# A change to a kernel

A Trainium2 kernel in raw Bass. Each change is traced through the code before it is run; then its result is given, and at the end why.

## The inputs

From the reference program:

~~~python
D_MODEL = 1024
BATCH = 1
SEQ = 256
DEPTH = 2
CHUNK = 64
EPS = 1e-6
ROPE_BASE = 10000.0
RET_HEADS = 4
RET_DIM = 128
RET_VDIM = 128
ATT_HEADS = 8
ATT_DIM = 64
ATT_LEFT_CHUNKS = 8
REL_CLIP = 128
REL_SIZE = CHUNK - 1 + REL_CLIP + 1
SB_HEADS = 16
SB_DIM = 64
SB_BLOCK = 128
N_EXPERTS = 16
N_GROUPS = 4
TOP_K = 2
D_EXPERT = 512
N_EVEN = (DEPTH + 1) // 2
N_ODD = DEPTH // 2
RET_W = RET_HEADS * RET_DIM
RET_VW = RET_HEADS * RET_VDIM
ATT_W = ATT_HEADS * ATT_DIM
EVEN_IN = 2 * RET_W + 2 * RET_VW + 3 * ATT_W
EVEN_MIX = RET_VW + ATT_W
EVEN_SPLITS = (RET_W, 2 * RET_W, 2 * RET_W + RET_VW, 2 * RET_W + 2 * RET_VW,
               2 * RET_W + 2 * RET_VW + ATT_W, 2 * RET_W + 2 * RET_VW + 2 * ATT_W)
SB_W = SB_HEADS * SB_DIM
ODD_IN = 3 * SB_W
HEAD_DIM = 64
ROPE_DIM = HEAD_DIM // 4
ROPE_THETA = 500000.0
Q_BLOCK = 128
FOX_HEADS = D_MODEL // (2 * HEAD_DIM)
NSA_HEADS = D_MODEL // (2 * HEAD_DIM)
NSA_KV_GROUPS = 2
NSA_HPG = NSA_HEADS // NSA_KV_GROUPS
def setup_inputs(seed=0):
    out = dict(first_inputs(seed))
    for name, value in second_inputs(seed + 1).items():
        if name != "x":
            out[name + "_2"] = value
    return out
def setup_inputs(seed=0):
    import zlib
    import numpy as np
    out = dict(_drawn_inputs(seed))
    spreads = {}
    factors = {'att_q_norm_g': 8.0,
     'att_k_norm_g': 3.837,
     'ev_cmp_pos_k_2': 29.431,
     'ev_cmp_pos_v_2': 4.089,
     'od_lambda_2': 8.0,
     'od_subln_g_2': 64.0,
     'att_rel_bias': 3.241}
    for name, (base, spread) in spreads.items():
        noise = np.random.default_rng([zlib.crc32(name.encode()), seed]).standard_normal(out[name].shape)
        drawn = base * np.exp(spread * noise) if base else spread * noise
        out[name] = __import__('jax').numpy.asarray(drawn.astype(out[name].dtype))
    for name, factor in factors.items():
        out[name] = (out[name] * factor).astype(out[name].dtype)
    return out
~~~

## The kernel

This version passes the check below. Parts that the changes do not touch are left out, as marked.

~~~python
import concourse.bass as bass
from concourse import mybir
from contextlib import ExitStack
import numpy as np
F32 = mybir.dt.float32
F32R = mybir.dt.float32r
I32 = mybir.dt.int32
ALU = mybir.AluOpType
ACT = mybir.ActivationFunctionType
AX = mybir.AxisListType
S, D = 256, 1024
TB = S // 128
KD = D // 128
CHUNK = 64
RET_HEADS, RET_DIM = 4, 128
ATT_HEADS = 8
HD = 64
EXPERTS, GROUPS, PER_GROUP, D_EXP = 16, 4, 4, 512
D_FF = 2816
EVEN_IN, ODD_IN, EV_IN, OD_IN = 3584, 3072, 2848, 3072
# ... lines 21 to 23 left out
RING = 3
TILE = 2048
SPLITS = 3
# ... lines 27 to 29 left out
FFN_STEPS = D_FF // FFN_STEP
PASSES = GROUPS
# ... lines 32 to 34 left out
MEM_ORDER = [("k", 0), ("v", 0), ("v", 1), ("k", 1)]
EVEN_ORDER = [0, 1, 4, 5, 2, 6, 3]
PASS_TILES = 6 * PER_GROUP
EV_ORDER = [3, 4, 5, 0, 1, 2]
class Count:
    def __init__(self, sem, at=0):
        self.sem, self.at, self.n = sem, at, 0
    def up(self):
        self.n += 1
        return self.sem, 1
    def now(self):
        return self.sem, self.at + self.n
class Plan:
    def __init__(self):
        self.tiles, self.chunks, self.turns, self.splits = [], [], {}, []
# ... lines 50 to 54 left out
    def tile(self, user="pe", split=True):
# ... lines 56 to 59 left out
            t["order"] = self.pe_tiles
# ... lines 61 to 78 left out
        self.chunks.append(dict(q=len(self.chunks), tile=tile, ready=ready, evac=evac, done=self.evac[evac]))
        return len(self.chunks) - 1
    def turn(self, name, items):
        self.turns[name] = (self.n_turns, items)
        self.n_turns += items
def make_plan():
    p = Plan()
    st = {"ada": [], "mem": []}
# ... lines 87 to 97 left out
    def ada(count):
        for _ in range(count):
            j = len(st["ada"])
            st["ada"].append(p.tiles_of(2, user="sum" if j in SUMMED else "ada"))
# ... lines 102 to 104 left out
    def mem():
        st["mem"].append(p.tile(user="mem"))
# ... lines 107 to 117 left out
    for l in range(2):
        p.turn(f"mem{l}", KD)
    p.turn("a0h1", KD)
    for j in range(7):
        group("even_in", "act")
        ada(ADA_EVEN.count(j))
    ada(ADA_A0)
    for j in range(2):
# ... lines 126 to 132 stand in the diff
        group("odd_in", "act", then=mem if j == 1 else lambda: None)
        ada(1 <= j <= ADA_ODD)
# ... lines 135 to 141 stand in the diff
            st["cmp"] = p.tiles_of(2, split=False)
        group("ev_in", "act", min(512, EV_IN - 512 * j))
    p.turn("b0sparse", 8)
    p.turn("b0forget", 8)
    proj("ev_out", D, "dve")
    mem()
# ... lines 148 to 159 left out
def build(nc, a, out):
    plan, st = make_plan()
    tiles, chunks, turns = plan.tiles, plan.chunks, plan.turns
    ctx = ExitStack()
    with ctx:
# ... lines 165 to 176 left out
        X = sb("x_state", [128, TB, D])
        NB = sb("normed", [128, TB, D])
        PR = sb("projected", [128, TB * EVEN_IN])
        QK = sb("qk_features", [128, 16, S])
        AUX = sb("aux", [128, 3072])
# ... lines 182 to 186 left out
        CS = sb("constants", [128, a["consts"].shape[1]])
        GM = sb("feature_gains", [128, 12, KD])
        MOD = sb("modulation", [128, 2, 48])
        SCL = sb("gain_times_scale", [128, 4, KD])
# ... lines 191 to 195 left out
        RW = sb("router_w", [128, KD, EXPERTS])
        RB = sb("router_b", [128, EXPERTS])
        SCR = sb("scratch", [128, 8, 384])
        ST = sb("small", [128, 320])
        VAR = sb("variance", [128, 32])
        ROOT = sb("root", [128, 32])
        RSD = sb("reciprocal_root", [128, 32])
        SS = sb("square_sums", [128, 8])
        PART = sb("partial_variance", [128, 4])
        EPS_ = sb("epsilon", [128, 1])
# ... lines 206 to 219 left out
        ident, ones = CS[:, 0:128], CS[:, 256:384]
        before = CS[:, 128:256]
        strict = CS[:, 128:512]
        upto = CS[:, 512:640]
        after = CS[:, 640:768]
# ... lines 225 to 236 left out
        bias = AUX[:, :].rearrange("p (h n) -> p h n", h=ATT_HEADS)
        HT = QK[:, 0:8, :]
# ... lines 239 to 246 left out
        PS = ctx.enter_context(nc.psum_tensor("banks", [128, 8, 512], F32))
        B = [PS[:, i, :] for i in range(8)]
# ... lines 249 to 254 left out
        high_ready, split_ready = sem("weights_high_ready"), sem("weights_split")
# ... lines 256 to 260 left out
        copied = {"act": sem("chunk_taken_by_act"), "dve": sem("chunk_taken_by_dve")}
        ada_used, ada_copied, ada_summed = sem("ada_weights_used"), sem("ada_strips_copied"), sem("ada_summed")
        mem_used, mem_taken = sem("mem_weights_used"), sem("mem_keys_values_taken")
        mod_ready = sem("mod_in_psum")
        mod_taken = sem("mod_taken")
        c_loaded = sem("c_and_a_chunk_loaded")
        turned = sem("transposed")
        turn_taken = [sem("transposed_taken_by_act"), sem("transposed_taken_by_dve")]
# ... lines 269 to 272 left out
        vec_done, act_done = sem("vec_done"), sem("act_done")
        squares = sem("squares_summed")
        var_ready, root_ready, normed = sem("variance_ready"), sem("root_ready"), sem("normed")
        x_ready, consts_made = sem("x_ready"), sem("constants_made")
# ... lines 277 to 296 left out
        scales_ready, gains_loaded, b1_mixed = sem("scales_ready"), sem("gains_loaded"), sem("b1_mixed")
        ask_act, told_act = sem("asked_of_act"), sem("done_by_act")
        plan_ready = sem("routing_ready")
        router_ready = sem("router_products")
# ... lines 301 to 305 left out
        NAMES = ["silu", "hidden", "turned", "turned_high", "turned_split", "y_high", "y_taken", "scattered", "multiplied", "added",
                 "used"]
        moe = {n: sem("moe_" + n) for n in NAMES[:-1]}
# ... lines 309 to 323 left out
        rows_high, rows_by_vector = sem("token_rows_high"), sem("token_rows_by_vector")
        PRR, SCRR, AUXR, NBR = [rounded(name, n) for name, n in (("projected", 5632), ("scratch", 3072), ("aux", 3072),
                                                                 ("normed", TB * D))]
        YH = PRR[:, 0:4096]
        YL = [SCRR[:, 0:2048], AUXR[:, 0:2048]]
        NH = [SCRR[:, 2048:3072], AUXR[:, 2048:3072]]
        NL = [NBR[:, tb * D:(tb + 1) * D] for tb in range(TB)]
        CHOSEN = PRR[:, 4096:4352].rearrange("p (t n) -> p t n", t=TB)
        SEL = CHOSEN.bitcast(F32)
# ... lines 333 to 338 stand in the diff
        FUS = [PR[:, 1536 + 256 * i:1792 + 256 * i] for i in range(2)]
        HHL = PARTS[:, 0:4096].rearrange("p (i k n) -> p k i n", i=2, k=KD)
        FHH, FHL = PARTS[:, 4096:4608], PARTS[:, 4608:5120]
        def slot(n):
            return W[:, n % RING, :]
# ... lines 344 to 352 left out
            s = tiles[n]["split"]
            return [ap.rearrange("p (k n) -> p k n", k=k) for ap in (high(s), low(s))]
        HIGH_AHEAD, LOW_AHEAD = {"a0": (4, 5), "b0": ()}, {"a0": (4, 6), "b0": ()}
        PASS_ORDER = [("g", 0), ("u", 0), ("g", 1), ("u", 1), ("d", 0), ("g", 2), ("u", 2), ("d", 1),
# ... lines 357 to 382 left out
        class Pairs:
# ... lines 384 to 398 left out
            def item(self, i, P):
                name = self.name
                kind, p, b = name[:2], i, 0
# ... lines 402 to 476 left out
        def _(eng):
# ... lines 478 to 490 left out
            def load(n, src):
                for i in range(2):
                    free(n, i)
                    load_half(n, i, src)
# ... lines 495 to 498 left out
            def ada(count=1):
# ... lines 500 to 509 left out
                eng.wait_ge(weights_used, tiles[plan.splits[s]]["order"] + 1)
# ... lines 511 to 513 left out
            def mem():
                kind, l = MEM_ORDER[loaded_mems[0]]
                load(st["mem"][loaded_mems[0]], a[{"k": "ca_wk_2", "v": "ca_wv_2"}[kind]][l])
                loaded_mems[0] += 1
            def stream(name, w):
                for j, (ts, _) in enumerate(st[name]):
                    group(ts, w[j])
            mats = {"g": "exp_w_gate", "u": "exp_w_up", "d": "exp_w_down"}
            def expert_source(l, kind, group, e, half):
                w = a[mats[kind]][l].rearrange("(g e) i x p n -> g e i x p n", e=PER_GROUP)
                return w[group, e, half]
# ... lines 525 to 542 stand in the diff
                eng.wait_ge(plan_ready, 2 * l + 1)
                over = eng.value_load(FLAG[0:1, 0:1], min_val=0, max_val=1)
                group = eng.value_load(FLAG[0:1, 1:2], min_val=0, max_val=GROUPS - 1)
                with eng.If(over == 1):
                    eng.wait_ge(split_ready, 2 * (tiles[base + PASSES * PASS_TILES + SPLITS - 1]["split"] + 1))
                    for i, (kind, e) in enumerate(PASS_ORDER):
                        for half in range(2):
                            n = 2 * i + half
                            if n >= RING:
                                eng.wait_ge(ovf[l]["used"], n - RING + 1)
# ... lines 553 to 556 left out
            def feed_forward(l):
                base = st[f"ffn{l}"]
# ... lines 559 to 563 left out
                first_split = tiles[base]["split"]
                if tiles[base - 1]["user"] == "mem":
                    eng.wait_ge(mem_used, tiles[base - 1]["order"] + 1)
                with eng.Fori(0, (FFN_STEPS - 1) // 2) as it:
                    for j in range(6):
                        n = base + 2 + j
                        src = source(j % 3, it * 2 + 1 + j // 3)
# ... lines 571 to 627 left out
        def _(eng):
# ... lines 629 to 636 left out
                eng.wait_ge(split_ready, 2 * (tiles[n]["split"] + 1))
# ... lines 638 to 652 left out
            def stay_busy(bank, count):
                for _ in range(count):
                    eng.matmul(B[bank][:, :], FILL[:, :], FILL[:, :].unsqueeze(1).to_broadcast([128, 4, 128]),
                               start=True, stop=True, skip_group_check=True)
            def turn(name, source, busy=()):
                first, items = turns[name]
                for i in range(items):
                    x = first + i
                    if i >= 4 and busy:
                        stay_busy(4, busy[i - 4])
                    if x >= 4:
                        eng.wait_ge(turn_taken[x % 2], (x - 4) // 2 + 1)
                    for tb in range(TB):
                        mm = eng.transpose(B[x % 4][:, tb * 128:(tb + 1) * 128], source(i, tb), ident)
                    mm.then_inc(*trn.up())
            def turns_taken(name):
                first, items = turns[name]
                for e in range(2):
                    eng.wait_ge(turn_taken[e], (first + items) // 2)
# ... lines 672 to 719 left out
                              (high(tiles[t]["split"])[:, 0:4 * n], low(tiles[t]["split"])[:, 0:4 * n])]
# ... lines 721 to 730 left out
            def project(name, width=lambda j: 512, between=lambda j: None, fresh=None, halfway=lambda j: None):
                for j, (ts, qs) in enumerate(st[name]):
                    group(ts, qs, width(j), None if j else fresh, lambda: halfway(j))
                    between(j)
            def ada_part(j, i, bank):
                if j in IN_SPLITS:
                    n = IN_SPLITS.index(j)
                    if i == 0:
                        eng.wait_ge(chunk_loaded[n], 16 + 32)
                    w = (IN_HIGH, IN_LOW)[i][:, (len(st["even_in"]) * 2 - 3 + n) % SPLITS, :]
                else:
                    t = st["ada"][j][i]
                    loaded(t)
                    w = slot(t)
                w = w.rearrange("p (k n) -> p k n", k=4)
                for k in range(4):
                    mm = eng.matmul(B[bank][32 * k:32 * (k + 1), :], CF[:, 4 * i + k:4 * i + k + 1].to_broadcast([128, 32]),
                                    w[:, k, :], start=i == 0, stop=i == 1, skip_group_check=True)
                mm.then_inc(ada_used, 1)
            def ada_parts(j, bank):
                for i in range(2):
                    ada_part(j, i, bank)
            def modulate(j, bank, after=0, at=0):
                acc, bank = ACC[j % 2], B[bank]
                if j in SUMMED:
                    column = ones[:, 0:1]
                    eng.wait_ge(ada_summed, 2 * (tiles[st["ada"][j][1]]["order"] + 1))
                else:
                    column = one_in_32
                    eng.wait_ge(ada_copied, STRIPS.index(j) + 1)
                if after:
                    eng.wait_ge(mod_taken, after)
                if (j % 12) // 2 in (2, 5):
                    mm = eng.matmul(bank[:, :], column.to_broadcast([128, 128]), acc, start=True, stop=True)
                else:
                    for i in range(4):
                        mm = eng.matmul(bank[:, at + i:at + i + 1], acc[:, i * 128:(i + 1) * 128], column,
                                        start=True, stop=True)
                mm.then_inc(mod_ready, 1)
# ... lines 770 to 785 left out
            def turn_normed(name, busy=()):
                normed_n[0] += 1
                eng.wait_ge(normed, normed_n[0])
                turn(name, lambda i, tb: NB[:, tb, i * 128:(i + 1) * 128], busy)
# ... lines 790 to 978 left out
            def scatter(m, taken, sources):
                for c in range(4):
                    h, tb = c // 2, c % 2
                    backs = [BACK[:, back * S + tb * 128:back * S + (tb + 1) * 128] for back, _ in sources]
                    for i, (_, y) in enumerate(sources):
                        eng.matmul(B[4 + c][:, :], backs[i], YH[:, y * D + h * 512:y * D + (h + 1) * 512],
                                   start=i == 0, stop=False)
                    if c == 0:
                        eng.wait_ge(m["y_taken"], taken)
                    for i, (_, y) in enumerate(sources):
# ... lines 989 to 1001 stand in the diff
                eng.matmul(B[7][:, 4:8], ones, hot[:, 0, :], start=True, stop=False)
                eng.matmul(B[7][:, 4:8], before, hot[:, 1, :], start=False, stop=True)
                eng.matmul(B[7][:, 8:12], ones, hot[:, 0, :], start=True, stop=False)
                eng.matmul(B[7][:, 8:12], ones, hot[:, 1, :], start=False, stop=True).then_inc(router_ready, 1)
# ... lines 1006 to 1013 stand in the diff
                combine_weights()
                stay_busy(0, 6)
                eng.wait_ge(mod_taken, 16 + 8 * l)
                first_split = tiles[base]["split"]
                with eng.Fori(0, PASSES) as p:
                    def wait_tile(i):
                        eng.wait_ge(split_ready, p * 2 * PASS_TILES + 2 * (first_split + i + 1))
                        return high(first_split + i), low(first_split + i)
                    experts_pass(moe, p + PASSES * l, p + 5 * l, wait_tile, False)
# ... lines 1023 to 1118 left out
                            mm.then_inc(feature_turned, 2)
                    features_wait(RET_HEADS)
# ... lines 1121 to 1134 stand in the diff
            turn_normed("a1h1", (2, 2, 2, 2))
            def in_odd(j):
                if 2 <= j:
                    modulate(14 + j, 2 + j % 2, 13 + j)
# ... lines 1139 to 1142 left out
            eng.wait_ge(mod_taken, 20)
            P1 = pview(ODD_IN)
            eng.wait_ge(copied["act"], chunks[st["odd_in"][-1][1][-1]]["done"])
# ... lines 1146 to 1148 left out
            def stick_scores(t):
# ... lines 1150 to 1152 left out
                for to, keys, asks in ((slice(0, 256), slice(0, 128), slice(0, 256)),
                                       (slice(256, 384), slice(128, 256), slice(128, 256))):
                    for e in range(2):
                        rows = slice(HD * e, HD * (e + 1))
# ... lines 1157 to 1160 left out
            for t in range(STICKS + 2):
# ... lines 1162 to 1173 left out
                if t >= 2:
# ... lines 1175 to 1180 left out
                    for e in range(2):
                        h, rows = 2 * (t - 2) + e, slice(HD * e, HD * (e + 1))
                        v = [P1[:, jb, 2048 + HD * h:2048 + HD * (h + 1)] for jb in range(TB)]
                        eng.matmul(B[6][rows, 0:256], v[0], A[:, e, 0:256], start=True, stop=False)
                        mm = eng.matmul(B[6][rows, 128:256], v[1], A[:, e, 256:384], start=False, stop=True)
                    mm.then_inc(stick_valued, 1)
                if t in (2, 4, 6, 8):
                    modulate(19 + t // 2, 7, 19 + t // 2)
# ... lines 1189 to 1198 stand in the diff
            HC = ST[:, 0:60]
            def sparse_source(i, tb):
# ... lines 1201 to 1297 left out
                s0, f0 = tiles[base]["split"], FFN_STEPS * l
# ... lines 1299 to 1364 left out
        def _(eng):
# ... lines 1366 to 1375 left out
            def splits(end):
                while at_split[0] < end:
                    s = at_split[0]
                    at_split[0] += 1
                    t = tiles[plan.splits[s]]
                    for i in range(2):
                        eng.wait_ge(w_loaded[t["slot"]][i], t["loaded"])
                        if s >= SPLITS and i == 0:
                            eng.wait_ge(weights_used, tiles[plan.splits[s - SPLITS]]["order"] + 1)
                        eng.activation(half_of(high(s), i, t["size"]), half_of(slot(t["n"]), i, t["size"]), ACT.Copy)\
                           .then_inc(high_ready, 1)
# ... lines 1387 to 1391 left out
            def take_turned(name, dst, affine=None, split=False):
                first, items = turns[name]
                for i in range(items):
                    x = first + i
                    if x % 2 == 0:
                        eng.wait_ge(turned, x + 1)
                        if affine is None or affine(i) is None:
                            ins = eng.activation(dst(i), B[x % 4][:, 0:S], ACT.Copy)
                        else:
                            g, s = affine(i)
                            if s is None:
                                ins = eng.activation(dst(i), B[x % 4][:, 0:S], ACT.Copy, scale=g)
                            else:
                                ins = eng.activation(dst(i), B[x % 4][:, 0:S], ACT.Identity, scale=g, bias=s)
                        ins.then_inc(turn_taken[0], 1)
                    if split and i % 2 == 1:
                        high_features(i - 1, 2, (x + 1) // 2)
# ... lines 1409 to 1423 left out
                    last = min(end, tiles[ts[1]]["split"] + 3)
# ... lines 1425 to 1428 left out
            sq, warmed = [0], [0]
            def warm(function):
                warmed[0] += 1
                eng.activation(WARM[:, warmed[0] - 1:warmed[0]], EPS_[:, :], function)
            def square(dst, src, at):
                sq[0] += 1
                eng.activation(dst, src, ACT.Square, accum_out=SS[:, at:at + 1]).then_inc(squares, 1)
# ... lines 1436 to 1442 left out
            def norm_x(n):
                warm(ACT.Sqrt)
                for tb in range(TB):
                    if n:
                        eng.wait_ge(x_ready, 2 * n - 1 + tb)
                    elif tb == 0:
                        eng.wait_ge(x_loaded, 16)
                    square(NB[:, tb, :], X[:, tb, :], tb)
                    if n:
                        eng.wait_ge(squares, sq[0])
                        eng.activation(ROOT[:, tb:tb + 1], SS[:, tb:tb + 1], ACT.Sqrt, scale=1.0 / D, bias=EPS_[:, :])\
                           .then_inc(root_ready, 1)
# ... lines 1455 to 1460 stand in the diff
                eng.wait_ge(squares, sq[0])
                eng.activation(ROOT[:, to:to + 1], SS[:, sums:sums + 1], ACT.Sqrt, scale=1.0 / D,
                               bias=PART[:, part:part + 1]).then_inc(root_ready, 1)
            def norm_rows(places):
                seen = set()
                for i, (bank, h, tb, ready) in enumerate(places):
# ... lines 1467 to 1487 left out
            def norm_project(name, done):
                qs = [(q, j, tb) for j, (_, pair_) in enumerate(st[name]) for tb, q in enumerate(pair_)]
                warm(ACT.Sqrt)
                for j, (ts, _) in enumerate(st[name]):
                    splits(tiles[ts[1]]["split"] + 3)
                norm_rows(chunk_places(qs))
                norm_new_x(done)
            def await_ask():
                asked[0] += 1
                eng.wait_ge(ask_act, asked[0])
# ... lines 1498 to 1568 left out
            def experts_pass(m, P, G, l, y, used_at, high_at, exact):
# ... lines 1570 to 1615 left out
                eng.wait_ge(m["used"], used_at(2 * PLACE["d", 3] + 1))
                for h in range(2):
# ... lines 1618 to 1636 stand in the diff
                        for x in range(2):
                            eng.wait_ge(w_loaded[t["slot"]][x], t["loaded"] + p * (16 * PASS_TILES // RING))
                            if x == 0:
                                eng.wait_ge(weights_used, p * PASS_TILES + (t["order"] - SPLITS + 1))
                            eng.activation(half_of(high(t["split"]), x), half_of(slot(t["n"]), x), ACT.Copy)\
# ... lines 1642 to 1648 left out
            def feature(i):
                return HT[:, i, :]
            def copy_ada(j, bank):
                eng.wait_ge(ada_used, 2 * (STRIPS.index(j) + 1))
                eng.activation(ACC[j % 2], B[bank][:, :], ACT.Copy).then_inc(ada_copied, 1)
            def take_mem(m, halves):
                kind, l = MEM_ORDER[m]
# ... lines 1656 to 1679 left out
            end = tiles[st["even_in"][-1][0][1]]["split"] + 1
# ... lines 1681 to 1686 left out
                last = min(end, tiles[ts[1]]["split"] + 3)
# ... lines 1688 to 1711 left out
            def in_a0(t):
# ... lines 1713 to 1718 left out
                if t <= 3:
                    copy_ada(10 + t, 6)
                if t == 3:
                    eng.wait_ge(ada_used, 2 * (STRIPS.index(IN_SPLITS[-1]) + 1))
            copy_ada(9, 6)
            attention(Pairs("a0", P0), HIGH_AHEAD["a0"], in_a0)
# ... lines 1725 to 1737 stand in the diff
            take_project("odd_in", lambda j, tb: P1[:, tb, j * 512:(j + 1) * 512],
                         tiles[st["odd_in"][-1][0][1]]["split"] + 1)
            take_turned("a1qk", lambda i: QK[:, i, :], lambda i: (HD ** -0.5, None) if i < 8 else None)
            eng.preload_act_table_set("natural_log_exp_and_others")
            for t in range(STICKS + 3):
                if t < STICKS:
                    eng.wait_ge(stick_scored, t + 1)
                    g = stick_logs_at(t)
                    eng.activation(g, stick_banks(t), ACT.Abs).then_inc(*done.up())
                    eng.wait_ge(*done.now())
                    eng.activation(g, g, ACT.Exp, scale=-1.0).then_inc(*done.up())
                    eng.wait_ge(*done.now())
                    eng.activation(g, g, ACT.Ln, bias=1.0).then_inc(stick_log, 1)
# ... lines 1751 to 1755 left out
                if 2 <= t < STICKS + 2:
                    eng.wait_ge(stick_valued, t - 1)
                    eng.activation(HH[:, t - 2, :], B[6][:, 0:S], ACT.Copy).then_inc(stick_high, 1)
# ... lines 1759 to 1767 stand in the diff
            P2 = pview(EV_IN)
            first_split = tiles[st["ev_in"][0][0][0]]["split"]
            for j, (ts, qs) in enumerate(st["ev_in"]):
                lo = 512 * EV_ORDER[j]
                splits(first_split + (4, 6, 8, 10, 11, 12)[j])
                if j == 4:
                    eng.wait_ge(gates_summed, 1)
                    eng.activation(CT, B[2][:, 0:S], ACT.Copy).then_inc(gates_copied, 1)
                if j == 5:
                    eng.wait_ge(cmp_dve, 4)
                    eng.activation(ST[:, 60:120], ST[:, 60:120], ACT.Tanh, scale=0.7978845608028654).then_inc(cmp_act, 1)
# ... lines 1779 to 1797 left out
            for e in range(2):
                rows = slice(HD * e, HD * (e + 1))
# ... lines 1800 to 1810 left out
                s = tiles[st[f"caq{l}"][0]]["split"]
# ... lines 1812 to 1820 left out
            def feed_forward(l):
# ... lines 1822 to 1824 left out
                splits(tiles[st[f"caq{l}"][0]]["split"] + 5)
                base, f0 = tiles[st[f"ffn{l}"]], FFN_STEPS * l
# ... lines 1827 to 1859 left out
                end = tiles[st[f"ffn{l}"] + 3 * FFN_STEPS - 1]["order"] + 1
# ... lines 1861 to 1885 left out
        def _(eng):
            vec = Count(vec_done)
            V = eng.tensor_tensor
            told, roots, sqn = [0], [0], [0]
            def settle():
                eng.wait_ge(*vec.now())
# ... lines 1892 to 1894 left out
            def wide(ap, *shape):
                return ap.to_broadcast(list(shape))
# ... lines 1897 to 1900 left out
            def splits(end):
                while at_split[0] < end:
                    s = at_split[0]
                    at_split[0] += 1
                    n = plan.splits[s]
                    for i in range(2):
                        eng.wait_ge(high_ready, 2 * s + i + 1)
                        low_half(s, n, i, tiles[n]["size"])
# ... lines 1909 to 1912 left out
            def take_turned(name, dst, affine=None, split=False):
# ... lines 1914 to 1937 left out
            def normalise(src):
# ... lines 1939 to 1942 left out
                ins.then_inc(normed, 1)
            def norm_x():
                sqn[0] += TB
                for tb in range(TB):
                    roots[0] += 1
                    eng.wait_ge(root_ready, roots[0])
                    eng.reciprocal(RSD[:, tb:tb + 1], ROOT[:, tb:tb + 1]).then_inc(*vec.up())
# ... lines 1950 to 1963 stand in the diff
                        tmp = PR[:, (q % 4) * 512:(q % 4 + 1) * 512]
                        V(tmp, B[4 + q % 4][:, :], GB[:, gate, j * 512:(j + 1) * 512], ALU.mult).then_inc(copied["dve"], 1)
# ... lines 1966 to 1971 stand in the diff
            taken = copied["dve"]
            def low_parts(count, gain=None, first=0):
# ... lines 1974 to 1990 left out
            def add_normed(gain, places, done, new=True):
                seen = set()
                for i, (bank, h, tb) in enumerate(places):
# ... lines 1994 to 1997 left out
                    to = slice(h * 512, (h + 1) * 512)
                    V(NB[:, tb, to], B[bank][:, :], GB[:, gain, to], ALU.mult).then_inc(taken, 1)
                    if tb in seen:
# ... lines 2001 to 2005 left out
                        for x in range(2):
                            to = slice(x * 512, (x + 1) * 512)
# ... lines 2008 to 2026 left out
                splits(tiles[st[name][1][0][1]]["split"] + 3)
# ... lines 2028 to 2119 left out
            def copy_ada(j, bank):
                eng.wait_ge(ada_used, 2 * (STRIPS.index(j) + 1))
                eng.tensor_copy(ACC[j % 2], B[bank][:, :]).then_inc(ada_copied, 1)
# ... lines 2123 to 2128 left out
                    acc, t = ACC[j % 2], tiles[st["ada"][j][k // 4]]
# ... lines 2130 to 2144 left out
            def ada_take(j, bank, at=0):
                l, i = j // 12, j % 12
                if i == 4:
                    eng.wait_ge(gates_loaded, 16 * (l + 1))
                eng.wait_ge(mod_ready, j + 1)
                bank, to = B[bank], MOD[:, l, 4 * i:4 * i + 4]
                ada_taken[0] += 1
                if i // 2 in (2, 5):
                    g = GB[:, int(i // 2 == 5), (i % 2) * 512:(i % 2 + 1) * 512]
                    V(g, bank[:, :], g, ALU.add).then_inc(mod_taken, 1)
                else:
                    V(to, bank[:, at:at + 4], ABF[:, l, 4 * i:4 * i + 4], ALU.add).then_inc(mod_taken, 1)
                if i in (3, 9):
                    n = 2 * l + i // 6
                    eng.wait_ge(mod_taken, ada_taken[0])
                    at = 8 + 24 * (i // 6)
                    eng.scalar_tensor_tensor(out=SCL[:, n, :], in0=MOD[:, l, at:at + 8], scalar=1.0, in1=GM[:, n, :],
                                             op0=ALU.add, op1=ALU.mult).then_inc(scales_ready, 1)
            def route(l):
# ... lines 2164 to 2193 left out
                V(hot, mark, wide(gid.unsqueeze(2), 128, TB, GROUPS), ALU.is_equal).then_inc(groups_chosen, 1)
                base, rest = ST[:, 232:234], ST[:, 234:236]
                eng.tensor_scalar(base, gid, 8.0, float(SLOTS), ALU.add, ALU.mult).then_inc(*vec.up())
                settle()
                eng.tensor_scalar(rest, base, -1.0, float(SLOTS * (GROUPS - 1)), ALU.mult, ALU.add).then_inc(*vec.up())
                G = [SCR[:, tb, 0:64].rearrange("p (g j i) -> p g j i", g=4, j=4) for tb in range(TB)]
                E = [SCR[:, 2 + tb, 0:64].rearrange("p (g j i) -> p g j i", g=4, j=4) for tb in range(TB)]
                other = [wide(v4(sel)[:, tb].unsqueeze(2), 128, 4, 4, 4) for tb in range(TB)]
# ... lines 2202 to 2209 stand in the diff
                eng.tensor_reduce(pos, rk, AX.X, ALU.add).then_inc(*vec.up())
                settle()
                late, slot_in = ST[:, 230:232], ST[:, 236:238]
                eng.scalar_tensor_tensor(out=late, in0=pos, scalar=float(SLOTS), in1=rest, op0=ALU.is_ge, op1=ALU.mult)\
                   .then_inc(*vec.up())
                V(slot_in, pos, base, ALU.add).then_inc(*vec.up())
# ... lines 2216 to 2325 left out
            def add_scattered(m, l, n0):
                for c in range(4):
# ... lines 2328 to 2332 left out
                    eng.wait_ge(m["multiplied"], n)
                    xs = X[:, tb, h * 512:(h + 1) * 512]
# ... lines 2335 to 2352 stand in the diff
                        t = tiles[first["n"] + i]
                        for x in range(2):
                            eng.wait_ge(high_ready, p * 2 * PASS_TILES + (2 * t["split"] + x + 1))
                            low_half(t["split"], t["n"], x)
                    experts_pass(moe, p + PASSES * l, p + 5 * l, p,
                                 lambda i: p * PASS_TILES + (first["order"] + i + 1), low_at, False)
# ... lines 2359 to 2365 left out
            def feature(i):
# ... lines 2367 to 2389 left out
            def in_even(j):
# ... lines 2391 to 2404 left out
                if j == 3:
                    eng.wait_ge(a0_squared, 4)
                    for x in range(2):
                        for tb in range(TB):
                            to = 16 * tb + 8 * x
# ... lines 2410 to 2428 left out
            def in_a0(t):
# ... lines 2430 to 2439 left out
                if t == 1:
                    for i in range(2):
                        parts[0] += 2
                        eng.wait_ge(features_high, parts[0])
                        hl, hh = [ap[:, 2 * i:2 * i + 2, :].rearrange("p k n -> p (k n)") for ap in (HL, HH)]
                        V(hl, B[2 + i][:, :], hh.bitcast(F32), ALU.subtract).then_inc(features_split, 2)
# ... lines 2446 to 2455 stand in the diff
            def in_odd(j):
                if j >= 2:
                    ada_take(14 + j, 2 + j % 2)
            eng.tensor_scalar(minus_upto, before, 1.0, None, ALU.subtract).then_inc(*vec.up())
            eng.tensor_scalar(minus_ones, ones, -1.0, None, ALU.mult).then_inc(*vec.up())
            eng.tensor_copy(stick_ident, ident).then_inc(*vec.up())
            eng.tensor_scalar(stick_mask, strict, 1.0, 2.0 ** 100, ALU.subtract, ALU.mult).then_inc(*vec.up())
# ... lines 2463 to 2467 left out
            for t in range(STICKS + 3):
# ... lines 2469 to 2474 left out
                if 2 <= t < STICKS + 2:
                    eng.wait_ge(stick_high, t - 1)
                    V(HL[:, t - 2, :], B[6][:, 0:S], HH[:, t - 2, :].bitcast(F32), ALU.subtract).then_inc(stick_split, 1)
                if t < STICKS:
                    ada_steps(2)
                if t in (2, 4, 6, 8):
# ... lines 2481 to 2489 stand in the diff
            P2 = pview(EV_IN)
            ANG, N_, CSB = SCR[:, 0, 0:32], SCR[:, 0, 32:64], SCR[:, 4, 0:32]
# ... lines 2492 to 2646 left out
                s = tiles[st[f"caq{l}"][0]]["split"]
# ... lines 2648 to 2654 left out
                splits(tiles[st[f"caq{l}"][0]]["split"] + 5)
# ... lines 2656 to 2823 left out
    lead, (rows, columns) = w.shape[:-2], w.shape[-2:]
    blocks, steps = columns // width, rows // (256 * tiles)
    w = w.reshape(lead + (tiles, 2, steps, 128, blocks, width))
    at = len(lead)
    order = tuple(range(at)) + tuple(at + i for i in (4, 0, 1, 3, 2, 5))
# ... lines 2829 to 2851 left out
    rows = [g("norm1_g")[0], g("norm2_g")[0], g("norm1_g")[1], g("norm2_g")[1]]
# ... lines 2853 to 2863 left out
    at = np.clip(np.arange(S)[:, None] - np.arange(S)[None, :], -(CHUNK - 1), 128) + CHUNK - 1
# ... lines 2865 to 2881 left out
~~~

## The check

Each version is built for the chip and then run in the instruction-level simulator with its race detector on. The run must end, and the outputs must be finite and agree with the reference within bounds. A version can fail by a data race, a semaphore race, a deadlock, NaN or inf, wrong values, a read of memory that it has not written, or a refusal by the build. The simulator fills memory that was never written with NaN and refuses most reads of bytes that still belong to an earlier tile.

## Change 1, to the kernel above

~~~diff
--- before.py
+++ after.py
@@ -126,7 +126,7 @@
         ada(j)
         group("even_out", "dve")
     ada(ADA_OUT - 1)
-    p.turn("a0h2", KD)
+    p.turn("a0raw", 4)
     experts(0)
     p.turn("a1h1", KD)
     for j in range(6):
@@ -135,7 +135,7 @@
     p.turn("a1qk", 16)
     ada(ADA_A1)
     proj("odd_out", D, "dve")
-    p.turn("a1h2", KD)
+    p.turn("a1raw", 4)
     experts(1)
     for j in EV_ORDER:
         if j == EV_ORDER[-1]:
@@ -333,6 +333,8 @@
         SLOT_ROWS = PR[:, 5640:6664]
         BACK = PRR[:, 4352:5632]
         WSL = PR[:, 5632:5636]
+        RWG = PR[:, 6664:6792].rearrange("p (k n) -> p k n", k=KD)
+        ROUTER_SHIFT = PR[:, 6792:6808]
         FSG = [PR[:, 256 * i:256 * (i + 1)] for i in range(2)]
         FHE = PR[:, 512:1024]
         FGS = [PR[:, 1024 + 256 * i:1280 + 256 * i] for i in range(2)]
@@ -525,18 +527,17 @@
             def experts(l):
                 base = st[f"moe{l}"]
                 first_split = tiles[base]["split"]
-                for n in range(base - RING, base):
-                    if "split" in tiles[n]:
-                        eng.wait_ge(split_ready, 2 * tiles[n]["split"] + 2)
-                    else:
-                        eng.wait_ge({"ada": ada_used, "mem": mem_used}[tiles[n]["user"]], tiles[n]["order"] + 1)
-                with eng.Fori(0, PASSES) as g:
+                for i, (kind, e) in enumerate(PASS_ORDER):
+                    for half in range(2):
+                        load(base + 2 * i + half, expert_source(l, kind, 0, e, half))
+                with eng.Fori(0, PASSES - 1) as g:
                     for i, (kind, e) in enumerate(PASS_ORDER):
                         for half in range(2):
                             n = base + 2 * i + half
-                            src = expert_source(l, kind, g, e, half)
+                            src = expert_source(l, kind, g + 1, e, half)
+                            done = 2 * (first_split + 2 * i + half - RING + PASS_TILES)
                             for x in range(2):
-                                eng.wait_ge(split_ready, 2 * (first_split + 2 * i + half - RING) + x + 1 + g * 2 * PASS_TILES)
+                                eng.wait_ge(split_ready, done + x + 1 + g * 2 * PASS_TILES)
                                 load_half(n, x, src)
             def overflow(l):
                 base = st[f"moe{l}"]
@@ -989,13 +990,36 @@
                         mm = eng.matmul(B[4 + c][:, :], backs[i], YL[h][:, y * 512:(y + 1) * 512],
                                         start=False, stop=i == len(sources) - 1)
                     mm.then_inc(m["scattered"], 1)
+            def shift_products(l):
+                for k in range(KD):
+                    mm = eng.matmul(B[2][:, 0:EXPERTS], MOD[:, l, 24 + k:25 + k].to_broadcast([128, 128]), RW[:, k, :],
+                                    start=k == 0, stop=k == KD - 1)
+            def turn_raw(tb, first, rows):
+                eng.wait_ge(x_ready, rows)
+                for h in range(2):
+                    for k in range(4):
+                        at = (4 * h + k) * 128
+                        mm = eng.transpose(B[first + h][:, k * 128:(k + 1) * 128], X[:, tb, at:at + 128], ident)
+                    mm.then_inc(*trn.up())
             def route(l):
-                for tb in range(TB):
+                eng.wait_ge(scales_ready, 3 * l + 3)
+                normed_n[0] += TB
+                turn_raw(0, 2, 4 * l + 1)
+                if l == 0:
+                    ada_part(15, 0, 6)
+                    eng.wait_ge(mod_taken, 15)
+                turn_raw(1, 0, 4 * l + 2)
+                seen = turns[f"a{l}raw"][0] // 2
+                for tb, taken in enumerate(turn_taken):
                     for k in range(KD):
-                        mm = eng.matmul(B[6][:, tb * 16:(tb + 1) * 16], HT[:, k, tb * 128:(tb + 1) * 128], RW[:, k, :],
+                        if k % 4 == 0:
+                            eng.wait_ge(taken, seen + k // 4 + 1)
+                        mm = eng.matmul(B[4 + tb][:, tb * 16:(tb + 1) * 16], HT[:, k, tb * 128:(tb + 1) * 128], RWG[:, k, :],
                                         start=(k == 0), stop=(k == KD - 1))
-                mm.then_inc(router_ready, 1)
-                stay_busy(0, 5)
+                    mm.then_inc(router_ready, 1)
+                if l == 0:
+                    ada_part(15, 1, 6)
+                stay_busy(0, 0 if l == 0 else 5)
                 hot = ST[:, 256:264].rearrange("p (t g) -> p t g", t=TB)
                 eng.wait_ge(groups_chosen, l + 1)
                 eng.matmul(B[7][:, 0:4], before, hot[:, 0, :], start=True, stop=True)
@@ -1006,8 +1030,10 @@
             def experts(l):
                 route(l)
                 base = st[f"moe{l}"]
-                stay_busy(0, 8)
-                eng.wait_ge(rows_by_vector, 5 * l + 1)
+                if l == 0:
+                    modulate(15, 7, at=260)
+                stay_busy(0, 2 if l == 0 else 4)
+                eng.wait_ge(rows_by_vector, 6 * l + 2)
                 gather(5 * l)
                 turn_rows(5 * l)
                 eng.wait_ge(plan_ready, 2 * l + 2)
@@ -1121,14 +1147,13 @@
             attention(Pairs("a0", P0), in_a0)
             eng.wait_ge(mod_taken, 13)
             eng.wait_ge(out_split, PAIR_OUTS["a0"])
-            eo = [q for _, qs in st["even_out"] for q in qs]
-            project("even_out", halfway=lambda j: modulate(14, 1, at=4) if j else ada_parts(14, 0))
-            eng.wait_ge(copied["dve"], chunks[eo[1]]["done"])
-            ada_parts(15, 6)
-            eng.wait_ge(mod_taken, 15)
-            turn_normed("a0h2")
-            turns_taken("a0h2")
-            modulate(15, 7, at=260)
+            def within_out(j):
+                if j == 0:
+                    ada_parts(14, 0)
+                    shift_products(0)
+                else:
+                    modulate(14, 1, at=4)
+            project("even_out", halfway=within_out)
             experts(0)
             eng.wait_ge(moe["multiplied"], 2)
             mem_steps(16, [half_of(B[5], i, 512) for i in range(2)])
@@ -1189,10 +1214,7 @@
             stay_busy(0, 11)
             eng.wait_ge(mod_taken, 24)
             eng.wait_ge(stick_split, STICKS)
-            project("odd_out")
-            stay_busy(0, 13)
-            turn_normed("a1h2")
-            turns_taken("a1h2")
+            project("odd_out", halfway=lambda j: None if j else shift_products(1))
             experts(1)
             P2 = pview(EV_IN)
             LF = ST[:, 0:256].rearrange("p (t n) -> p t n", t=TB)
@@ -1455,6 +1477,19 @@
                 if not n:
                     eng.wait_ge(squares, sq[0])
                     take_root(SS, TB, D)
+            def norm_and_take_raw(l):
+                warm(ACT.Sqrt)
+                for tb in range(TB):
+                    eng.wait_ge(x_ready, 4 * l + 1 + tb)
+                    square(NB[:, tb, :], X[:, tb, :], tb)
+                    eng.wait_ge(squares, sq[0])
+                    eng.activation(ROOT[:, tb:tb + 1], SS[:, tb:tb + 1], ACT.Sqrt, scale=1.0 / D, bias=EPS_[:, :])\
+                       .then_inc(root_ready, 1)
+                    if tb == 0:
+                        for h in range(2):
+                            eng.wait_ge(turned, turns[f"a{l}raw"][0] + h + 1)
+                            eng.activation(HT[:, 4 * h:4 * h + 4, 0:128], B[2 + h].rearrange("p (k n) -> p k n", k=4), ACT.Copy)\
+                               .then_inc(turn_taken[0], 1)
             def root_of(sums, part, to):
                 roots[0] += 1
                 eng.wait_ge(var_ready, roots[0])
@@ -1618,19 +1653,24 @@
                     ins = eng.activation(YH[:, bass.ds(y * D + h * 512, 512)], B[h][:, :], ACT.Copy)
                 ins.then_inc(m["y_high"], 1)
             def experts(l):
+                first = tiles[st[f"moe{l}"]]
                 for tb in range(TB):
-                    ins = eng.activation(NH[tb], NB[:, tb, :], ACT.Copy)
-                ins.then_inc(rows_high, 1)
-                first = tiles[st[f"moe{l}"]]
-                splits(first["split"] + SPLITS)
-                eng.wait_ge(router_ready, 2 * l + 1)
-                eng.activation(ST[:, 0:32], B[6][:, 0:32], ACT.Sigmoid).then_inc(*told.up())
+                    eng.wait_ge(normed, 3 * l + tb + 3)
+                    eng.activation(NH[tb], NB[:, tb, :], ACT.Copy).then_inc(rows_high, 1)
+                    if tb == 0:
+                        warm(ACT.Sigmoid)
+                await_ask()
+                eng.activation(ST[:, 0:32], ST[:, 0:32], ACT.Sigmoid).then_inc(*told.up())
+                if l == 0:
+                    copy_ada(15, 6)
+                splits(first["split"] + 2)
                 take_rows(5 * l)
                 take_gathered(5 * l, l, 0)
                 eng.wait_ge(xg_taken, 36 * l + 4)
                 high_gathered(0)
-                eng.wait_ge(rows_by_vector, 5 * l + 5)
+                eng.wait_ge(rows_by_vector, 6 * l + 6)
                 high_gathered(1)
+                splits(first["split"] + SPLITS)
                 with eng.Fori(0, PASSES) as p:
                     def high_at(i):
                         t = tiles[first["n"] + i]
@@ -1725,13 +1765,11 @@
             splits(tiles[st["even_out"][-1][0][1]]["split"])
             copy_ada(14, 0)
             take_project("even_out", None, tiles[st["even_out"][-1][0][1]]["split"] + 1)
-            norm_x(1)
-            copy_ada(15, 6)
-            eng.wait_ge(scales_ready, 2)
-            take_turned("a0h2", feature, lambda i: (SCL[:, 1, i:i + 1], MOD[:, 0, 24 + i:25 + i]))
+            splits(tiles[st["moe0"]]["split"] + 1)
+            norm_and_take_raw(0)
             experts(0)
             norm_x(2)
-            eng.wait_ge(scales_ready, 3)
+            eng.wait_ge(scales_ready, 4)
             take_turned("a1h1", feature, lambda i: (SCL[:, 2, i:i + 1], MOD[:, 1, i:i + 1]), True)
             take_mem(0, B[5].rearrange("p (a n) -> p a n", a=2))
             P1 = pview(ODD_IN)
@@ -1759,9 +1797,7 @@
                 if t >= STICKS:
                     splits(at_split[0] + 1)
             take_project("odd_out", None)
-            norm_x(3)
-            eng.wait_ge(scales_ready, 4)
-            take_turned("a1h2", feature, lambda i: (SCL[:, 3, i:i + 1], MOD[:, 1, 24 + i:25 + i]))
+            norm_and_take_raw(1)
             experts(1)
             norm_whole_x(8)
             take_features(KD, lambda k: GM[:, 4, k:k + 1])
@@ -1950,14 +1986,42 @@
                     settle()
                     ins = eng.tensor_scalar(NB[:, tb, :], X[:, tb, :], RSD[:, tb:tb + 1], None, ALU.mult)
                 ins.then_inc(normed, 1)
+            def norm_and_take_raw(l):
+                sqn[0] += TB
+                for tb in range(TB):
+                    roots[0] += 1
+                    eng.wait_ge(root_ready, roots[0])
+                    eng.reciprocal(RSD[:, tb:tb + 1], ROOT[:, tb:tb + 1]).then_inc(*vec.up())
+                    settle()
+                    eng.tensor_scalar(NB[:, tb, :], X[:, tb, :], RSD[:, tb:tb + 1], None, ALU.mult).then_inc(normed, 1)
+                    if tb == 0:
+                        for h in range(2):
+                            eng.wait_ge(turned, turns[f"a{l}raw"][0] + h + 3)
+                            eng.tensor_copy(HT[:, 4 * h:4 * h + 4, 128:256], B[h].rearrange("p (k n) -> p k n", k=4))\
+                               .then_inc(turn_taken[1], 1)
+            def fold_gains(l):
+                eng.wait_ge(scales_ready, 3 * l + 2)
+                V(RWG, RW[:, :, :], wide(SCL[:, 2 * l + 1, :].unsqueeze(2), 128, KD, EXPERTS), ALU.mult).then_inc(*vec.up())
+                eng.tensor_copy(ROUTER_SHIFT, B[2][:, 0:EXPERTS]).then_inc(scales_ready, 1)
+            def take_logits(l):
+                for tb in range(TB):
+                    eng.wait_ge(router_ready, 3 * l + tb + 1)
+                    to = slice(tb * EXPERTS, (tb + 1) * EXPERTS)
+                    ins = eng.scalar_tensor_tensor(out=ST[:, to], in0=B[4 + tb][:, to], scalar=RSD[:, tb:tb + 1],
+                                                   in1=ROUTER_SHIFT, op0=ALU.mult, op1=ALU.add)
+                ins.then_inc(ask_act, 1)
+            def low_rows(l, tb):
+                eng.wait_ge(rows_high, 2 * l + tb + 1)
+                V(NL[tb], NB[:, tb, :], NH[tb].bitcast(F32), ALU.subtract).then_inc(rows_by_vector, 1)
             def project(name, end=len(plan.splits), between=lambda j: None, before=lambda j: None):
                 for j, (ts, _) in enumerate(st[name]):
                     before(j)
                     splits(min(end, tiles[ts[1]]["split"] + 3))
                     between(j)
-            def add_projected(name, gate, end=len(plan.splits)):
+            def add_projected(name, gate, end=len(plan.splits), ahead=lambda j: None, behind=lambda j: None):
                 for j, (ts, qs) in enumerate(st[name]):
                     splits(min(end, tiles[ts[1]]["split"] + 3))
+                    ahead(j)
                     for tb, q in enumerate(qs):
                         c = chunks[q]
                         eng.wait_ge(by_name[c["ready"][0]], c["ready"][1])
@@ -1966,6 +2030,7 @@
                         eng.wait_ge(copied["dve"], c["done"])
                         xs = X[:, tb, j * 512:(j + 1) * 512]
                         V(xs, xs, tmp, ALU.add).then_inc(*((x_ready, 1) if j == 1 else vec.up()))
+                    behind(j)
             def finish_x():
                 for tb in range(TB):
                     eng.memset(FINI[:, tb:tb + 1], 0.0).then_inc(x_ready, 1)
@@ -2202,8 +2267,9 @@
                 own = [wide(v4(sel)[:, tb].unsqueeze(3), 128, 4, 4, 4) for tb in range(TB)]
                 for tb in range(TB):
                     V(E[tb], other[tb], own[tb], ALU.is_equal).then_inc(*vec.up())
+                low_rows(l, 1)
                 eng.wait_ge(groups_chosen, l + 1)
-                eng.wait_ge(router_ready, 2 * l + 2)
+                eng.wait_ge(router_ready, 3 * l + 3)
                 rk, pos = ST[:, 204:212].rearrange("p (t g) -> p t g", t=TB), ST[:, 212:214]
                 V(rk, B[7][:, 0:8].rearrange("p (t g) -> p t g", t=TB), hot, ALU.mult).then_inc(*vec.up())
                 settle()
@@ -2335,18 +2401,16 @@
                     V(xs, xs, TMP[c % 2], ALU.add).then_inc(m["added"], 1)
                 eng.wait_ge(m["added"], n0 + 4)
             def experts(l):
-                eng.wait_ge(rows_high, l + 1)
-                for tb in range(TB):
-                    ins = V(NL[tb], NB[:, tb, :], NH[tb].bitcast(F32), ALU.subtract)
-                ins.then_inc(rows_by_vector, 1)
                 first = tiles[st[f"moe{l}"]]
-                splits(first["split"] + SPLITS)
+                low_rows(l, 0)
+                take_logits(l)
+                route(l)
                 if l == 0:
                     ada_take(15, 7, 260)
-                route(l)
                 take_gathered(5 * l, l, 1)
                 low_gathered(5 * l)
                 copy_back(5 * l, 0)
+                splits(first["split"] + SPLITS)
                 eng.wait_ge(backs_copied, 5 * l + 1)
                 with eng.Fori(0, PASSES) as p:
                     def low_at(i):
@@ -2446,10 +2510,13 @@
                 if t <= 5:
                     ada_take(8 + t, 7 if t <= 4 else 1)
             attention(Pairs("a0", P0), LOW_AHEAD["a0"], in_a0)
-            add_projected("even_out", 0, tiles[st["even_out"][-1][0][1]]["split"] + 1)
-            ada_take(14, 1, 4)
-            norm_x()
-            take_turned("a0h2", feature, lambda i: (SCL[:, 1, i:i + 1], MOD[:, 0, 24 + i:25 + i]))
+            def in_even_out(j):
+                if j:
+                    ada_take(14, 1, 4)
+                    splits(tiles[st["moe0"]]["split"] + 1)
+            add_projected("even_out", 0, tiles[st["even_out"][-1][0][1]]["split"] + 1, in_even_out,
+                          lambda j: None if j else fold_gains(0))
+            norm_and_take_raw(0)
             experts(0)
             norm_x()
             take_turned("a1h1", feature, lambda i: (SCL[:, 2, i:i + 1], MOD[:, 1, i:i + 1]), True)
@@ -2481,9 +2548,8 @@
                     ada_take(19 + t // 2, 7)
                 if t >= STICKS:
                     splits(at_split[0] + 1)
-            add_projected("odd_out", 0)
-            norm_x()
-            take_turned("a1h2", feature, lambda i: (SCL[:, 3, i:i + 1], MOD[:, 1, 24 + i:25 + i]))
+            add_projected("odd_out", 0, behind=lambda j: None if j else fold_gains(1))
+            norm_and_take_raw(1)
             experts(1)
             norm_whole_x()
             low_parts(KD, lambda k: GM[:, 4, k:k + 1])
~~~

### Trace

1. Hunks in order.
- Plan: turns a0h2, a1h2 (8 items) become a0raw, a1raw (4 items).
- New `RWG` = PR[6664:6792], `ROUTER_SHIFT` = PR[6792:6808].
- DMA `experts`: first pass through `load`, loop of 3 passes, `split_ready`.
- Tensor: `shift_products` (bank 2), `turn_raw` (banks 0 to 3), router logits into banks 4 and 5, `ada_part(15)` in bank 6, `modulate(15, 7)` moved, `rows_by_vector` 6l+2; `within_out`; odd_out hook.
- Scalar: `norm_and_take_raw`; Sigmoid in place on ST[0:32]; `copy_ada(15)` moved; splits regrouped; `scales_ready` 3 to 4.
- Vector: `norm_and_take_raw`, `fold_gains`, `take_logits`, `low_rows`, hooks, `router_ready` 3l+3, `ada_take(15)` after `route`.

2. Turn counters. `turn_raw` twice gives 4 increments of `turned`, matching 4 planned items. Scalar waits first+1, first+2 and adds 2 to `turn_taken[0]`; Vector waits first+3, first+4 and adds 2 to `turn_taken[1]`. All earlier turns are even, so `seen` = first//2 and the router waits seen+1 (k=0), seen+2 (k=4). Do the later waits `(x-4)//2+1` hold? For a1h1's first item that is seen+1; Tensor has already waited seen+2 on both semaphores. Consistent.

3. `scales_ready`. Order on Vector: j=3 (1), j=9 (2), fold_gains(0) (3), j=15 (4), j=21 (5), fold_gains(1) (6). `fold_gains` waits 2 and 5, Tensor `route` waits 3 and 6, Scalar a1h1 waits 4 for SCL[2]. All match, with a single incrementing engine. The removed Scalar wait for SCL[1] served a0h2; Scalar later sees `normed`, which Vector raises after its own wait of 2.

4. `normed`. If a0h1 gives 1, raw0 gives 2 and 3, a1h1 gives 4, raw1 gives 5 and 6. Scalar waits `3*l + tb + 3`: 3, 4 for l=0, which would need a1h1's increment if only one came before. Resolution: if a0h1 gave 1, Scalar at tb=1 would wait for 4, raised only after experts(0), a deadlock. The printed `normalise` also does `ins.then_inc(normed, 1)`, and a norm for mem0 comes before a0h1. With the norm for mem0 the count before raw0 is 2, giving 3, 4, then 5, then 6, 7, exactly 3l+tb+3. The call sites of `normalise` are left out; the stride 3 per layer agrees with the printed calls.

5. Other counters. `router_ready`: 2 logits plus 1 per layer, waits 1, 2, 3 and 4, 5, 6. `rows_high`: 2 per layer, waits 2l+tb+1. `rows_by_vector`: one more per layer, 6l+2 and 6l+6. `x_ready`: old `norm_x(1)` waited 1, 2 and `norm_x(3)` 5, 6, equal to 4l+1+tb. `await_ask` pairs with the `ask_act` increment of `take_logits`; the `told` wait in Vector `route` is left out.

6. DMA. Pass g+1, tile k is global tile 24(g+1)+k; its slot last held tile 24(g+1)+k-3. The wait is 2(first+k-3+24)+x+1+48g, that tile's half. For g=0, k=0: 2·first+43 and +44; for g=2, k=23: 2(first+92)+x+1, tile 92 before tile 95. `free` is left out. Can it block? Scalar makes the high halves of tiles base, base+1 before `take_rows`; gather needs no weights, and the third split precedes the pass loop on both engines. The early `splits(moe0+1)` waits `weights_used` for the split tile three back, the second even_out tile, used in j=0, before `modulate(14)`. No cycle.

7. Is bank 2 ordered from `shift_products` to the Vector copy? `fold_gains` runs behind j=0, after `wait_ge(by_name[c["ready"][0]], c["ready"][1])`. The products are issued at `halfway`, before the later matmuls of that group. The Trainium skill, page PSUM — Partial Sum Buffer, states that matmuls start and complete in program order, so the chunk semaphore covers them. `turn_raw(0, 2)` rewrites bank 2 only after `scales_ready` 3l+3, attached to the copy. MOD[:, l, 24:32] comes from ada_take 6, 7 and 18, 19, covered by `mod_taken` 13 and 24.

8. RWG. Its increment is `vec.up()`; Tensor waits on the following copy first. Is that enough? For tb=0 the router also waits only on Scalar's `turn_taken[0]`. The same page calls the Vector queue strict FIFO, and the multiply precedes the copy there. Both names are written before their reads; `take_logits` follows a `settle()`. PR is 2·3584 = 7168 wide, so 6808 fits; the old contents are the P0 v columns, consumed by attention, which ends before `out_split`.

9. Banks 0, 1 for tb=1. Bank 0 is read by `copy_ada(14, 0)`; `modulate(14)` waits `ada_copied`. Bank 1 is read by `ada_take(14, 1, 4)`, closed by `mod_taken` 15. Banks 4 to 6: the chunk multiplies precede the adds raising `x_ready`; `ada_part(15, 0, 6)` follows `x_ready` 1, logits in bank 5 follow `x_ready` 2. Tensor writes bank 5 while Vector reads bank 4: separate banks. `stay_busy(0)` follows both `turn_taken[1]` waits.

10. Bank 6 group. start=True at i=0, accumulation at i=1; between them only banks 0, 1, 4, 5 are written. Bits survive. `copy_ada(15)` waits `ada_used`; ACC[1]'s previous reader, modulate 13, is covered by `mod_taken`.

11. Bank 7, layer 0. Before: `modulate(15, 7, at=260)` came ahead of `route`, and `ada_take(15)` ahead of `groups_chosen`, which gated the rank matmuls. Now Tensor issues the rank matmuls into B[7][:, 0:12], raises `router_ready` 3, then calls `modulate(15, 7, at=260)`. Its only wait is `ada_copied` (`after=0`); it writes B[7][:, 260:264]. Vector, after `wait_ge(router_ready, 3*l + 3)`, executes `V(rk, B[7][:, 0:8]..., hot, ALU.mult)`. Does anything order that read with the four matmuls? `ada_copied` comes from Scalar's `copy_ada(15)`, which depends on `ask_act` (`take_logits`, earlier than the read) and `ada_used`. It does not depend on the rk read, and the read does not wait on `mod_ready`; that wait sits in `ada_take(15)`, after `route`. `copy_ada(15)` follows the Sigmoid directly, while `groups_chosen` needs a Vector chain after that Sigmoid, so `ada_copied` is probably already met and the matmuls issue just as Vector is released. Both cover all 128 partitions. The Trainium skill, page PSUM — Partial Sum Buffer, states that a TensorE write and a Vector read in one bank and quadrant collide even at disjoint columns. Lines 1006 to 1013 are printed with only the `experts` header between the two points; `experts` shows `route(l)`, then `modulate`. The pair is unordered.

12. Values and legality. Logit = rstd·(x·(SCL·RW)) + shift·RW, equal to the old form; RSD is per token partition. `take_logits` has one PSUM tensor input. Transposes write 128 columns within one bank.

13. Weighing. Counters, ring waits and banks 0 to 6 close; step 4 rests partly on unprinted lines. The unordered pair in bank 7 exists on every schedule of layer 0 and the timing brings the two accesses together. The forecast is a PSUM bank conflict between `modulate(15, 7, at=260)` and the rk read.

Verdict before the run: it fails with a data race (chance of passing: 42 in 100).

### Result

The version failed with a data race.

~~~text
PsumBankConflict: PSUM bank conflict (core 0): DVE READ(banks) and the earlier PE WRITE(banks) both use PSUM bank 7, partitions 0-31, and nothing orders them: the earlier instruction is PE instruction #789 and engine DVE is only synchronized with PE instructions through #785.
Prior Instruction I-2657 :  PE Matmult out=[dt.float32@banks_set+3847:[[4096, 128], [1, 1]]] in=[dt.float32@constants_set+1508:[[1541, 128], [1, 1]], dt.float32@row_gains_set+2944:[[3072, 128], [1, 128]]] start_tensor_calc=True stop_tensor_calc=True tile_size=(128, 128) tile_position=(0, 0)  update:S[mod_in_psum]++1
Current Instruction I-10763 : DVE TensorTensor wait:S[router_products]>=3 out=[dt.float32@small_set+204:[[320, 128], [1, 8]]] in=[dt.float32@banks_set+3584:[[4096, 128], [1, 8]], dt.float32@small_set+256:[[320, 128], [1, 8]]] op=AluOpType.mult  update:S[vec_done]++1
~~~

## Trying a fix

Step 11 found this fault. PE instruction #789 is `modulate(15, 7, at=260)`, raising `mod_in_psum` in bank 7. DVE has waited for `router_products` 3, which covers PE only through #785, and reads columns 0 to 7. A repair must put write and take ahead of `groups_chosen`, so that no bank 7 use overlaps another.

~~~diff
--- before.py
+++ after.py
@@ -1020,4 +1020,5 @@
                 if l == 0:
                     ada_part(15, 1, 6)
+                    modulate(15, 7, at=260)
                 stay_busy(0, 0 if l == 0 else 5)
                 hot = ST[:, 256:264].rearrange("p (t g) -> p t g", t=TB)
@@ -1031,6 +1032,4 @@
                 route(l)
                 base = st[f"moe{l}"]
-                if l == 0:
-                    modulate(15, 7, at=260)
                 stay_busy(0, 2 if l == 0 else 4)
                 eng.wait_ge(rows_by_vector, 6 * l + 2)
@@ -2405,7 +2404,7 @@
                 low_rows(l, 0)
                 take_logits(l)
-                route(l)
                 if l == 0:
                     ada_take(15, 7, 260)
+                route(l)
                 take_gathered(5 * l, l, 1)
                 low_gathered(5 * l)
~~~

The modulation now precedes the rank matmuls, and Vector takes it before the chain that raises `groups_chosen`. The wait for `mod_taken` in `ada_take` closes its read. No cycle arises: `take_logits` releases the Sigmoid, Scalar copies bank 6, Tensor modulates, Vector continues. All counts stay the same. The remaining risk is a second fault later in layer 0 or in layer 1 that this stop hid, in lines left out. Chance of passing: 77 in 100.

The patched version passed the check.

The run confirms the order for this schedule; the patched version was not run on a chip. The patch cures the fault. The "must" is too strong: another bank also parts the accesses, such as bank 6 after `copy_ada(15, 6)`, if left-out lines leave it free. Nor must the take move for the reported pair: with `modulate` alone ahead of the rank matmuls, `router_ready` 3 already covers its write before the rank read. No run tested that move alone. The `ada_take` move alone would deadlock: Vector would wait for `mod_ready` from a `modulate` that Tensor issues only after `groups_chosen`, which Vector raises later.

## Why change 1 failed

The rule comes from the Trainium skill, page PSUM — Partial Sum Buffer: a TensorE write and a Vector read in one bank × quadrant collide even at disjoint columns. In the passing kernel `modulate` preceded `route` on Tensor, so `router_ready` covered it, and `ada_take` preceded Vector's `route`. Change 1 put `modulate` behind the matmul that raises `router_ready` 3 and `ada_take` behind the rank read, so no wait of that read covers the modulation.

On a chip, if the two overlap, the page gives `PSUM_COLLISION` and mostly wrong read data, here the ranks (not run).

The trace in hindsight. The forecast was right. Step 11 decided it, naming the pair the message reports. Step 4 rested on the left-out call sites of `normalise`; the patched version passes with the same `3 * l + tb + 3` waits, so the feared deadlock does not arise in the simulator. Step 5 (the `told` wait), step 6 (`free`), step 7 (where `halfway` falls inside the left-out `group`) and step 8 (the old PR contents) also leaned on unprinted lines; the patch leaves them unchanged and the run found no fault there. The message lists the matmul as the earlier access, which fits step 11's timing guess for this schedule only.

To carry over. When a matmul is moved behind the increment that releases a PSUM reader, check whether it writes that reader's bank and quadrant at any column, and whether a wait still orders the two.
